# A change to a kernel

A Trainium2 kernel in Tile. Each change is traced through the code before it is run; then its result is given, and at the end why.

## The inputs

From the reference program:

~~~python
D_MODEL = 1024
BATCH = 1
SEQ = 1024
DEPTH = 1
N_MEM = 256
RWKV_HEAD = 64
RWKV_WIDTH = D_MODEL
RWKV_HEADS = RWKV_WIDTH // RWKV_HEAD
DECAY_LORA = 64
AAA_LORA = 64
VRES_LORA = 32
RWKV_GN_EPS = 64e-5
CONV_WIDTH = D_MODEL
CONV_KERNEL = 31
LN_EPS = 1e-5
MEM_HEADS = 4
MEM_WIDTH = D_MODEL
MEM_HEAD_DIM = MEM_WIDTH // MEM_HEADS
N_BRANCH = 3
RMS_EPS = 1e-6
SHIFT_SIZES = (RWKV_WIDTH, RWKV_WIDTH, RWKV_WIDTH, DECAY_LORA, AAA_LORA)
REST_SIZES = (RWKV_WIDTH, 2 * CONV_WIDTH, CONV_WIDTH, MEM_WIDTH, MEM_WIDTH, N_BRANCH * D_MODEL)
RWKV_SHIFT = sum(SHIFT_SIZES)
N_IN = RWKV_SHIFT + sum(REST_SIZES)
_first_inputs = first_inputs
_narrow_inputs = first_inputs
DEPTH_2 = 2
GLA_HEADS = 4
GLA_DK = 32
GLA_DV = 64
GLA_RANK = 16
GLA_GATE_TEMP = 16.0
DIFF_HEADS = 4
DIFF_HD = 64
DIFF_DV = 2 * DIFF_HD
HGRN_HEADS = 4
HGRN_DK = 64
HGRN_DV = 64
CHUNK = 16
Q_BLOCK = 128
ROPE_THETA = 10000.0
EPS = 1e-6
F_FLOOR = 1e-30
GLA_W = GLA_HEADS * GLA_DV
IN_W = sum(IN_SIZES)
def setup_inputs(seed=0):
    out = dict(first_inputs(seed))
    for name, value in second_inputs(seed + 1).items():
        if name != "x":
            out[name + "_2"] = value
    return out
def setup_inputs(seed=0):
    import zlib
    import numpy as np
    out = dict(_drawn_inputs(seed))
    spreads = {}
    factors = {'norm_pre_2': 2.986,
     'norm_post_2': 6.221,
     'gla_wa2_fwd_2': 7.369,
     'gla_ba_fwd_2': 8.0,
     'gla_wa2_bwd_2': 7.09,
     'gla_ba_bwd_2': 8.0,
     'gla_norm_2': 8.0,
     'diff_lq1_2': 8.0,
     'diff_lk1_2': 8.0,
     'diff_lq2_2': 6.663,
     'diff_lk2_2': 8.0,
     'diff_norm_2': 8.0,
     'hgrn_lb_logits_2': 7.618,
     'hgrn_norm_2': 8.0}
    for name, (base, spread) in spreads.items():
        noise = np.random.default_rng([zlib.crc32(name.encode()), seed]).standard_normal(out[name].shape)
        drawn = base * np.exp(spread * noise) if base else spread * noise
        out[name] = __import__('jax').numpy.asarray(drawn.astype(out[name].dtype))
    for name, factor in factors.items():
        out[name] = (out[name] * factor).astype(out[name].dtype)
    return out
~~~

## The kernel

This version passes the check below. Parts that the changes do not touch are left out, as marked.

~~~python
import math
from collections import deque
from contextlib import ExitStack, nullcontext
import numpy as np
import concourse.bass as bass
import concourse.tile as tile
from concourse import mybir
F32 = mybir.dt.float32
R32 = mybir.dt.float32r
BF16 = mybir.dt.bfloat16
U8 = mybir.dt.uint8
AF = mybir.ActivationFunctionType
ALU = mybir.AluOpType
AX = mybir.AxisListType
PSUM = bass.MemoryType.PSUM
DRAM = bass.MemoryType.DRAM
# ... lines 17 to 26 stand in the diff
PREP_AT = (9, 11, 13, 15, 17, 19)
KAP = math.exp(-0.5)
_VECS = [("g_norm", 8), ("mu_shift", 25), ("w0", 8), ("a0", 8), ("k_k", 8), ("k_a", 8), ("r_k", 8),
         ("gn_g", 8), ("gn_b", 8), ("b_glu", 16), ("b_dw", 8), ("ln_g", 8), ("ln_b", 8),
         ("b_proj_conv", 8), ("g_mem_norm", 8), ("g_final", 8), ("norm_pre_2", 16), ("norm_post_2", 16)]
VOFF, _o = {}, 0
for _n, _w in _VECS:
    VOFF[_n] = _o
    _o += _w
for _n, _w in [("w_dw", 248), ("gla_ba_f", 2), ("gla_ba_b", 2), ("gla_norm", 2), ("diff_norm", 2),
               ("hgrn_norm", 2), ("lb", 4), ("lq", 2), ("lk", 2)]:
# ... lines 38 to 63 left out
_MASKS = np.ascontiguousarray(np.concatenate([_C.pop(f"blk{h}") for h in (1, 2, 4, 8, 16, 32)], axis=1).astype(np.float32))
# ... lines 65 to 69 left out
def _rope():
# ... lines 71 to 74 left out
    fr = p % 16 + 16 * (p // 32)
    sg = np.where(p % 32 < 16, -1.0, 1.0)
    return np.ascontiguousarray(np.stack([np.cos(ang)[fr], sg[:, None] * np.sin(ang)[fr]], 1).astype(np.float32))
def pack(inp):
    f = np.ascontiguousarray
    A = {}
    A["consts"] = f(np.concatenate([a for a in _C.values()], axis=1).astype(np.float32))
# ... lines 82 to 94 left out
    for n, w in _VECS:
        cols.append(inp[n].reshape(w, 128).T)
    cols.append(inp["w_dw"][0].reshape(31, 8, 128).transpose(2, 1, 0).reshape(128, 248))
    gh = (np.array([0, 2, 1, 3])[:, None] * 32 + np.arange(32)[None, :]).reshape(-1)
    cols.append(inp["gla_ba_fwd_2"][:, gh].T)
    cols.append(inp["gla_ba_bwd_2"][:, gh].T)
    cols.append(np.concatenate([inp["gla_norm_2"]] * 2, axis=1).T)
    cols.append(inp["diff_norm_2"].T)
    cols.append(np.concatenate([inp["hgrn_norm_2"]] * 2, axis=1).T)
    cols.append(inp["hgrn_lb_logits_2"].reshape(4, 128).T)
    cols.append(np.concatenate([inp["diff_lq1_2"], inp["diff_lq2_2"]], axis=1).T)
    cols.append(np.concatenate([inp["diff_lk1_2"], inp["diff_lk2_2"]], axis=1).T)
    A["vecs"] = f(np.concatenate(cols, axis=1))
# ... lines 108 to 124 left out
GQ, GK, GV, GG, DQ, DK, DV, DG, HQ, HZF, HZB, HI, HG = 0, 1, 2, 4, 6, 10, 14, 18, 22, 24, 26, 28, 30
class Stream:
    def __init__(self, tc, items):
        self.tc, self.q, self.g = tc, deque(items), None
    def burst(self, n=1):
        while n and (self.g or self.q):
            if self.g is None:
                self.g = self.q.popleft()()
            if self.g is None or next(self.g, True):
                self.g = None
            else:
                n -= 1
    def feed(self, n, late=0):
        with self.tc.high_priority(offset=-late):
            while n > 0 and (self.g or self.q):
                if self.g is None:
                    self.g = self.q.popleft()()
                for _ in self.g or ():
                    pass
                self.g = None
                n -= 1
    def reach(self, left):
        while len(self.q) > left or (len(self.q) == left and self.g):
            self.burst()
class Kern:
    def __init__(self, tc, A, out):
        self.tc, self.nc, self.A, self.out = tc, tc.nc, A, out
        self.pinned, self.one_table, self.wlo_g, self.step = False, None, False, 4
        self.D = {}
# ... lines 154 to 161 left out
    def act(self, out, in_, func=AF.Copy, **kw):
        with self.tc.issue_after(self.one_table) if self.one_table and func in (AF.Ln, AF.Exp) else nullcontext():
            self.nc.scalar.activation(out=out, in_=in_, func=func, **kw)
    def tt(self, out, a, b, op, eng=None):
        (eng or self.nc.vector).tensor_tensor(out=out, in0=a, in1=b, op=op)
    def mul(self, out, a, b, eng=None):
        self.tt(out, a, b, ALU.mult, eng)
    def stt(self, out, a, s, b, op0, op1):
        self.nc.vector.scalar_tensor_tensor(out=out, in0=a, scalar=s, in1=b, op0=op0, op1=op1)
    def ts(self, out, a, s1, s2, op0=ALU.mult, op1=ALU.add, eng=None):
        (eng or self.nc.vector).tensor_scalar(out=out, in0=a, scalar1=s1, scalar2=s2, op0=op0, op1=op1)
    def lo(self, out, src, hi, eng=None):
        self.tt(out, src, hi.bitcast(F32), ALU.subtract, eng)
    def put(self, o, sl, src, eng=None):
        self.act(o[0][:, sl], src)
        self.lo(o[1][:, sl], src, o[0][:, sl], eng)
    def wtile(self, src, ks=range(8), keep=None):
        wp, r = self.wp, []
        for k in range(0, 8, 4):
# ... lines 181 to 183 left out
            raw = wp.tile([128, 4, 128], F32, tag="wraw", name="wraw", bufs=2)
            self.nc.sync.dma_start(out=raw, in_=src[:, k:k + 4])
            hi, lo = (wp.tile([128, 4, 128], R32, tag=t, name=t) if keep is None else keep(f"{t}{k}") for t in ("whi", "wlo"))
            self.act(hi, raw)
            self.lo(lo, raw, hi, self.nc.gpsimd if k and self.wlo_g else None)
            r += [(hi[:, i], lo[:, i]) for i in range(4)]
        return r
    def mm3(self, ps, w, act, sl, ks=range(8), ends=None):
        first, last = (0, 7) if ends is None else ends
        for k in ks:
            (hi, lo), (ah, al) = w[k], act[k]
            for i, (l, r) in enumerate(((hi, ah), (hi, al), (lo, ah))):
                self.mm(ps, l, r[:, sl], k == first and i == 0, k == last and i == 2)
    def pin(self, ins):
        if self.pinned:
            self.tc.keep_in_program_order(ins)
    def mm(self, out, lhsT, rhs, start=True, stop=True):
        self.pin(self.nc.tensor.matmul(out, lhsT=lhsT, rhs=rhs, start=start, stop=stop))
    def tr(self, out, in_):
        self.pin(self.nc.tensor.transpose(out, in_, self.C("ident")))
    def mm2(self, out, lhsT, rhs, start=True, stop=True):
        for h in HEADS:
            self.mm(out[h], lhsT[h], rhs[h], start, stop)
    def build(self, upto=("rwkv", "comb", "layer0", "out0", "layer1", "out1")):
        nc, tc = self.nc, self.tc
        with ExitStack() as es:
            self.cp = es.enter_context(self.tpool(name="cp", bufs=1))
            self.wp = es.enter_context(self.tpool(name="wp", bufs=3))
            self.dr = es.enter_context(self.tpool(name="dr", bufs=1, space=DRAM))
            self.const = self.cp.tile([128, NCONST], F32, name="const")
# ... lines 214 to 221 stand in the diff
            self.oka = self.derived("k_a", 0, 8, -1.0, 1.0)
            self.hbg = self.derived("b_glu", 8, 8, 0.5, 0.0)
            self.hln = self.derived("ln_g", 0, 16, 0.5, 0.0)
            with self.tpool(name="hp", bufs=1) as hp:
                self.hT = [(hp.tile([128, 1024], R32, name=f"hh{k}"), hp.tile([128, 1024], R32, name=f"hl{k}"))
                           for k in range(8)]
                if "rwkv" in upto:
                    self.rwkv()
                if "comb" in upto:
                    self.combine()
# ... lines 232 to 236 left out
    def start(self, main):
        nc = self.nc
        with (self.tpool(name="nx", bufs=1) as p, self.tpool(name="nxp", bufs=1, space=PSUM) as pp,
              self.tpool(name="nxm", bufs=1, side="right") as pr, self.tpool(name="nxq", bufs=2, space=PSUM) as pm):
# ... lines 241 to 244 left out
            for k in range(8):
                x = p.tile([128, 1024], F32, name=f"x{k}")
                nc.sync.dma_start(out=x, in_=self.A["xT"][:, k])
                xs.append(x)
                sq = p.tile([128, 1024], F32, tag="sq", bufs=2, name="sq")
                self.act(sq, x, AF.Square)
                for h, sl in self.halves():
                    self.mm(ss[h], self.C("ones"), sq[:, sl], k == 0, k == 7)
            rs = p.tile([128, 1024], F32, name="rs")
            for h, sl in self.halves():
# ... lines 255 to 257 left out
            for h, sl in self.halves():
                for k in range(8):
                    t = xs[k][:, sl]
                    self.stt(t, t, self.V("g_norm", k), rs[:, sl], ALU.mult, ALU.mult)
                    self.put(self.hT[k], sl, t, nc.vector if h else nc.gpsimd)
            kv = Stream(self.tc, [lambda j=j: self.mem_kv(j, mT, pm) for j in range(16)])
            kv.feed(KV)
            n = 0
            while kv.q:
                main.feed(1)
                kv.feed(2)
                n += 1
            main.feed(LEAD - n)
# ... lines 271 to 274 left out
    def eps(self, i):
        o, _ = COFF["eps"]
        return self.const[:, o + i:o + i + 1]
    def spill(self, name):
        if name not in self.D:
            self.D[name] = self.dr.tile([128, 1024], F32, name=name)
        return self.D[name]
    def project(self, wsrc, evac, dst=None, halves=(0, 1)):
        w = self.wtile(wsrc)
        for h in halves:
            sl = slice(h * 512, h * 512 + 512)
            ps = self.fl.tile([128, 512], F32, tag="fl", name="ps")
            for k in range(0, 8, self.step):
                self.mm3(ps, w, self.hT, sl, range(k, k + self.step))
                if k + self.step < 8:
# ... lines 290 to 294 left out
    def staged(self):
        return self.stg.tile([128, 512], F32, tag="st", name="st")
    def p_shift(self, j, dst=None, out=None):
        mu, om = self.V("mu_shift", j), self.omu[:, j:j + 1]
        last = self.stg.tile([128, 1], F32, tag="last", name="last", bufs=2)
        def evac(h, sl, ps):
            t = self.staged() if out is None else out[:, sl]
# ... lines 302 to 309 left out
    def p_silu(self, w, dst):
        def evac(h, sl, ps):
            t = self.staged()
# ... lines 313 to 316 left out
    def p_silu_le(self, w, dst, halves=(0, 1)):
# ... lines 318 to 345 left out
    def p_glu(self, i, dst):
        ts = []
        def gate(h, sl, ps):
# ... lines 349 to 358 left out
    def rwkv(self):
        nc, tc = self.nc, self.tc
        with ExitStack() as es, ExitStack() as es1:
# ... lines 362 to 365 left out
            p1 = self.r1 = es1.enter_context(self.tpool(name="r1", bufs=1, side="right"))
            p2, p3, p4 = self.r2, self.r3, self.r4 = pool("r2", 2), pool("r3", 3), pool("r4", 4)
# ... lines 368 to 380 left out
            left = bursts - taken
            for u, U in enumerate(units):
# ... lines 383 to 387 left out
                for s in range(STEPS):
# ... lines 389 to 400 left out
                    done = left * (u * STEPS + s) // (16 * STEPS)
# ... lines 402 to 459 left out
    def taps(self, i, h):
        nc, p1 = self.nc, self.r1
# ... lines 462 to 495 left out
        for n, _ in enumerate(self.unit_gram(units[0])):
# ... lines 497 to 499 left out
        for _ in prep:
            yield
        yield from self.unit_prep_end(units[1])
    def unit_prep(self, U):
        nc = self.nc
        pr, sl = U["pr"], U["sl"]
        p1, p2, p4, mmp, tp = self.r1, self.r2, self.r4, self.mmp, self.tp
# ... lines 507 to 517 left out
        zps = mmp.tile([128, 512], F32, tag="mm", name="zps")
# ... lines 519 to 523 left out
        aps = mmp.tile([128, 512], F32, tag="mm", name="aps")
# ... lines 525 to 542 left out
        self.act(ei, d, AF.Exp, scale=KAP)
# ... lines 544 to 548 left out
        self.act(sq, k, AF.Square, scale=self.V("k_k", pr))
        nps = mmp.tile([128, 512], F32, tag="mm", name="nps")
# ... lines 551 to 554 left out
        self.act(ri, ri, AF.Ln, scale=2.0 ** 16)
        self.act(ri, ri, AF.Exp, scale=-0.5, bias=self.eps(3))
# ... lines 557 to 560 left out
    def unit_prep_end(self, U):
# ... lines 562 to 564 left out
        for q in range(2):
            qs = slice(4 * q, 4 * q + 4)
            AR = self.r4.tile([128, 4, 128], F32, tag="AR", name="AR")
# ... lines 568 to 574 left out
        self.act(kp, av, AF.Identity, scale=self.V("k_a", pr), bias=self.oka[:, pr:pr + 1])
# ... lines 576 to 580 left out
        bps = self.mmp.tile([128, 512], F32, tag="mm", name="bps")
# ... lines 582 to 587 left out
    def unit_gram(self, U):
        nc = self.nc
        p1, p2, p4, tp = self.r1, self.r2, self.r4, self.tp
# ... lines 591 to 594 left out
        psum = lambda: tp.tile([128, 512], F32, tag="t", name="tps")
# ... lines 596 to 608 left out
        def grams(q, i):
            AR, n = U["AR"][q], 4 * q + i
            if i == 0:
# ... lines 612 to 615 left out
                MMs.append(p4.tile([128, 4, 2, 64], F32, tag="M", name="MM"))
            BK, MM = BKs[q], MMs[q]
# ... lines 618 to 623 left out
        def turned(q):
            bk = p4.tile([128, 2, 4, 64], F32, tag="bT", name="bk")
            tps = psum()
            for x in range(2):
                for i in range(2):
                    c0 = x * 256 + i * 128
                    self.tr(tps[:, c0:c0 + 128], BKs[q][:, x, 2 * i:2 * i + 2].rearrange("p n c -> p (n c)"))
            t5 = tps.rearrange("p (x n h c) -> p x n h c", x=2, n=2, h=2)
            for i, rows in enumerate(HEADS):
                for e, h in enumerate(HEADS):
                    self.act(bk[h, :, i::2], t5[rows, :, :, e])
            bks.append(bk)
        def values(q):
# ... lines 637 to 643 left out
            X, gKV = q4("X", p4), q4("gKV", p4)
# ... lines 645 to 710 left out
    def unit_chain(self, U, S):
        p2, p3 = self.r2, self.r3
        gN = U["gN"]
        yps = U["y"] = self.yp.tile([128, 512], F32, tag="y", name="yps")
        if S is not None:
            S1 = p3.tile([128, 64], F32, tag="S", name="S1")
            self.act(S1, S, scale=U["ecm"][:, 0:1])
            S = S1
        for n in range(8):
            q, i = divmod(n, 4)
            AR, X, gKV = U["AR"][q][:, i], U["X"][q][:, i], U["KV"][q][:, i]
# ... lines 722 to 740 left out
            Sn = p3.tile([128, 64], F32, tag="S", name="S")
            self.stt(Sn, c1[:, 128:192], gN[:, n:n + 1], gKV if first else gS, ALU.mult, ALU.add)
            self.mm2(ysl, SA, U["M"][q][:, i], first, True)
            S = U["S"] = Sn
# ... lines 745 to 749 left out
        pr, sl, bv, ys = U["pr"], U["sl"], U["bv"], U["ys"]
# ... lines 751 to 753 left out
        vps = self.mmp.tile([128, 512], F32, tag="mm", name="vps2")
        self.mm(vps, self.C("bones"), sq)
        yield
        self.act(sq, vps, AF.Ln, scale=1.0 / 64, bias=self.eps(1))
        self.act(sq, sq, AF.Exp, scale=-0.5)
        self.mul(ys, ys, sq)
        self.act(ys, ys, AF.Identity, scale=self.V("gn_g", pr), bias=self.V("gn_b", pr))
# ... lines 761 to 768 left out
    def halves(self):
        return [(h, slice(h * 512, h * 512 + 512)) for h in range(2)]
    def split_in(self, src, o, sl):
        r = self.staged()
        self.nc.sync.dma_start(out=r, in_=src[:, sl])
        self.put(o, sl, r)
# ... lines 775 to 783 left out
        for h, sl in self.halves():
# ... lines 785 to 789 left out
            ps = self.fl.tile([128, 512], F32, tag="fl", name="ps")
# ... lines 791 to 808 left out
        for _ in self.branch_tile(*args):
# ... lines 810 to 846 left out
        self.act(rs, rs, AF.Exp, scale=-0.5)
# ... lines 848 to 852 left out
    def mem_kv(self, i, mT, pp):
        j, v = divmod(i, 2)
        hd, e = divmod(j, 2)
        for n, shape in (f"mk{j}", [128, 256]), (f"mv{hd}", [128, 2, 256]):
            if n not in self.D:
                self.D[n] = self.dr.tile(shape, F32, name=n)
# ... lines 859 to 876 left out
    def mem(self, pool, O, burst, start):
        nc = self.nc
        p1, p2 = pool("m1", 1), pool("m2", 2)
        mmp, scp, ptp = pool("mmm", 2, space=PSUM), pool("msc", 2, space=PSUM), pool("mpt", 2, space=PSUM)
        def head(hd):
            kT, vm = [], p2.tile([128, 2, 2, 256], R32, tag="vm", name="vm")
            for e in range(2):
                r = self.staged()[:, 0:256]
                nc.sync.dma_start(out=r, in_=self.D[f"mk{2 * hd + e}"])
                kh, kl = (p1.tile([128, 256], R32, tag=t_, name=t_) for t_ in (f"kh{e}", f"kl{e}"))
# ... lines 887 to 904 left out
        def scores(q, kT, ts_):
# ... lines 906 to 914 left out
            P = p2.tile([128, 256], F32, tag="P", name="P")
# ... lines 916 to 935 left out
                ap = mmp.tile([128, 512], F32, tag="mm", name="ap")
# ... lines 937 to 945 left out
        self.pinned = True
        for i in range(32 + 3):
            if i < 32:
                hd, h, tt = i // 8, i // 4 % 2, i % 4
# ... lines 950 to 967 left out
        self.pinned = False
    def conv_ln(self, cl, sp):
        nc = self.nc
        hg, hb = self.hln[:, 0:8], self.hln[:, 8:16]
        f32 = lambda tag, **kw: cl.tile([128, 512], F32, tag=tag, name=tag, **kw)
        for h, sl in self.halves():
# ... lines 974 to 1007 left out
    def boundary(self, p2, sp, wout, Y, T, l, wk=None):
# ... lines 1009 to 1011 left out
        nxt = {None: 0, 0: 1, 1: None}[l]
        order = range(8) if l is None else LAST
        kept = {}
        for t0, t1 in ((0, 512), (512, 1024)) if l != 1 else CUT:
            sl = slice(t0, t1)
            tile_ = lambda tag, **kw: p2.tile([128, 512], F32, tag=tag, name=tag, **kw)[:, 0:t1 - t0]
            acc = [tile_(f"acc{i}", bufs=1) for i in range(2 if l is None else 1)]
            for j in range(8):
                w = kept.get(j) or self.wtile(wout[j], keep=None if wk is None or j < (2 if l else 2) else
                                              lambda t: wk.tile([128, 4, 128], R32, name=f"{t}{j}"))
                if wk is not None and j >= (2 if l else 2):
                    kept[j] = w
                ps = self.fl.tile([128, 512], F32, tag="fl", name="ps")[:, 0:t1 - t0]
                n = 0
                for k in order:
                    (hi, lo), (yh, yl) = w[k], Y[k]
                    for a, b in ((hi, yh), (hi, yl), (lo, yh)):
                        self.mm(ps, a, b[:, sl], n == 0, n == 23)
                        n += 1
                t = T[j][:, sl]
                if l is None:
                    x = tile_("raw")
                    nc.sync.dma_start(out=x, in_=self.A["xT"][:, j, sl])
                    self.tt(t, x, ps, ALU.add)
                else:
                    self.act(t, ps)
                for i in range(2 if l is None else 1):
                    sq = acc[i] if j == 0 else tile_("sq")
                    self.act(sq, t, AF.Square, scale=1.0 if i == 0 else self.V(g, g0 + j))
                    if j:
                        self.tt(acc[i], acc[i], sq, ALU.add, eng=nc.gpsimd)
            def rstd(a, name, scale=None):
                st = sp.tile([128, 512], F32, tag="st", name="st")[:, 0:t1 - t0]
                self.mm(st, self.C("ones"), a)
                r = tile_(name, bufs=1)
                src = st
                if scale is not None:
                    self.mul(r, st, scale)
                    self.mul(r, r, scale)
# ... lines 1051 to 1055 left out
            if l is None:
                r2 = rstd(acc[1], "r2", r1)
                for j in range(8):
                    t = T[j][:, sl]
                    self.stt(t, t, self.V(g, g0 + j), r1, ALU.mult, ALU.mult)
                    nc.sync.dma_start(out=self.d_x[j, :, sl], in_=t)
            else:
                a = tile_("acc1", bufs=1) if l == 0 else None
                for j in range(8):
                    t = T[j][:, sl]
                    x = tile_("raw")
                    nc.sync.dma_start(out=x, in_=self.d_x[j, :, sl])
                    self.stt(t, t, self.V(g, g0 + j), r1, ALU.mult, ALU.mult)
                    self.tt(t, t, x, ALU.add)
                    nc.sync.dma_start(out=self.d_x[j, :, sl] if l == 0 else self.out[j, :, sl], in_=t)
                    if l == 0:
                        sq = a if j == 0 else tile_("sq")
                        self.act(sq, t, AF.Square)
                        if j:
                            self.tt(a, a, sq, ALU.add, eng=nc.gpsimd)
                if l == 0:
                    r2 = rstd(a, "r2")
            if nxt is not None:
                for j in range(8):
                    t = T[j][:, sl]
                    self.stt(t, t, self.V("norm_pre_2", 8 * nxt + j), r2, ALU.mult, ALU.mult)
                    self.put(self.hT[j], sl, t)
    def layer_out(self, l):
        with ExitStack() as es:
            pool = lambda n, b, **kw: es.enter_context(self.tpool(name=n, bufs=b, **kw))
            self.logexp()
            p1, p2 = pool("e1", 1), pool("e2", 2)
            self.fl, sp = pool("efl", 2, space=PSUM), pool("est", 2, space=PSUM)
            T = [p1.tile([128, 1024], F32, name=f"t{j}") for j in range(8)]
            self.boundary(p2, sp, self.A["w_out_2"][l], self.hT, T, l, pool("ew", 1))
    def layer_stream(self, l):
        W = self.A["w_in_2"][l]
        P = lambda j, n, **kw: lambda **hs: self.p_func(W[j], self.spill(f"{n}_{l}"), **kw, **hs)
        S = lambda j, n: lambda **hs: self.p_silu_le(W[j], self.spill(f"{n}_{l}"), **hs)
        yield P(GQ, "s0q", scale=32.0 ** -0.5)
        yield P(GK, "s0k")
        yield lambda **hs: self.p_ga(l, **hs)
        for i, gates in enumerate((((GG, "g0"), (GG + 1, "g1")), ((HG, "g6"), (HG + 1, "g7")))):
            for n, j in (("z0", HZF), ("z1", HZB), ("q", HQ)):
                yield P(j + i, f"s{i + 1}{n}")
# ... lines 1101 to 1111 stand in the diff
        return t
    def layer(self, l):
        self.l = l
        with ExitStack() as es:
            self.logexp()
            stream = Stream(self.tc, self.layer_stream(l))
            with self.tpool(name="lfl", bufs=2, space=PSUM) as self.fl:
                first = [stream.q.popleft() for _ in range(FIRST)]
                for h in range(2):
                    for f in first:
                        for _ in f(halves=(h,)):
# ... lines 1123 to 1129 stand in the diff
        r = p.tile([128, 512], F32, tag="fr", name="fr", bufs=2)
        self.act(r, o, AF.Square)
        st = psum.tile([128, 512], F32, tag=tag, name="fst")
        self.mm(st, ones, r)
        self.act(r, st, AF.Ln, scale=inv, bias=self.eps(0))
        self.act(r, r, AF.Exp, scale=-0.5)
# ... lines 1136 to 1156 stand in the diff
                        self.act(Kd[c][me, sl], x[me])
                        self.act(Kd[c][ot, sl], x[me])
                        self.lo(kl[me, sl], x[me], Kd[c][me, sl])
                    else:
# ... lines 1161 to 1170 stand in the diff
            self.act(vt[:, 4 * h:4 * h + 4], tp.rearrange("p (n c) -> p n c", n=4))
        return vt
    def rope(self, pool, tags):
        r = [pool.tile([128, 1024], F32, tag=t, name="rope") for t in tags]
# ... lines 1175 to 1187 stand in the diff
                self.mul(lt[hs, e:e + 1], self.V("lq", l)[hs], self.V("lk", l)[hs])
            lps = opp.tile([128, 512], F32, tag="op", name="lps")
            self.mm(lps[:, 0:2], self.C("ones"), lt[:, 0:2])
            self.act(lt[:, 2:4], lps[:, 0:2], AF.Exp)
            self.tt(lt[:, 4:5], lt[:, 3:4], lt[:, 2:3], ALU.subtract)
            self.ts(lt[:, 5:6], lt[:, 4:5], 1.0, -li)
            nw = p1.tile([128, 1], F32, name="nw")
            self.ts(nw, self.V("diff_norm", l), 1.0 - li, 0.0)
            Qz = [[p1.tile([128, 128], R32, name=f"qz{s}{c}") for c in range(2)] for s in range(2)]
            for s in range(2):
# ... lines 1198 to 1200 left out
            def weights(Qs, Kd, kl, t0, D):
                P = []
                ts_, slot = slice(t0, t0 + 128), next(turn) % 2
                for c in range(2):
                    nc.gpsimd.tensor_copy(out=Qz[slot][c][HEADS[c]], in_=Qs[c][HEADS[c], ts_])
                for c in range(2):
                    sc = scp.tile([128, 1024], F32, tag="sc", name="sc")
                    for q, k, first in ((Qs[c][:, ts_], Kd[c], True), (Qz[slot][c], kl, False)):
                        for kb in range(2):
                            ks = slice(kb * 512, kb * 512 + 512)
                            self.mm(sc[:, ks], q, k[:, ks], first, not first)
                    nc.vector.reduce_max(out=D[:, c:c + 1], in_=sc, axis=AX.X, negate=True)
                    p = p3.tile([128, 1024], F32, tag="p", name="p")
                    self.act(p, sc, AF.Exp, bias=D[:, c:c + 1], accum_out=D[:, 2 + c:3 + c])
                    P.append(p)
                nc.vector.reciprocal(out=D[:, 4:6], in_=D[:, 2:4])
# ... lines 1217 to 1262 stand in the diff
        raw = self.wp.tile([128, 4, 128], F32, tag="wraw", name="wraw", bufs=2).rearrange("p a b -> p (a b)")
        self.nc.sync.dma_start(out=raw[:, 0:256], in_=self.A["w_ga"][l].rearrange("p k c -> p (k c)"))
        self.nc.sync.dma_start(out=raw[0:32, 256:512], in_=self.A["w_a2"][l])
        r3 = raw[:, 0:256].rearrange("p (k c) -> p k c", k=8)
        self.act(wh, r3)
        self.lo(wl, r3, wh)
        wa2 = self.staged()
        self.act(wa2[0:32, 0:256], raw[0:32, 256:512])
        dst = [self.spill(f"s0z{d}_{l}") for d in range(2)]
        for h in halves:
            sl = slice(h * 512, h * 512 + 512)
            ps = self.fl.tile([128, 512], F32, tag="fl", name="ps")
            w = [(wh[:, k], wl[:, k]) for k in range(8)]
            self.mm3(ps[0:32], w, self.hT, sl, range(4))
            yield
            self.mm3(ps[0:32], w, self.hT, sl, range(4, 8))
            ga = self.staged()
            self.act(ga[0:32], ps[0:32])
            for d in range(2):
                zp = self.fl.tile([128, 512], F32, tag="fl", name="zp")
                self.mm(zp, wa2[0:32, 128 * d:128 * d + 128], ga[0:32])
                x = self.staged()
# ... lines 1285 to 1287 left out
    def scans(self, l, stream):
        nc, tc = self.nc, self.tc
        with ExitStack() as es:
            pool = lambda n, b, **kw: es.enter_context(self.tpool(name="s" + n, bufs=b, **kw))
            p1, p2 = self.s1, self.s2 = pool("1", 1), pool("2", 2)
            self.s3 = pool("3", 3)
            self.fl, self.qt, self.qa, self.qo = (pool("fl", 2, space=PSUM), pool("t", 2, space=PSUM),
                                                 pool("a", 2, space=PSUM), pool("o", 2, space=PSUM))
            self.msk = p1.tile([128, 384], U8, name="msk")
            m = self.staged()[:, 0:384]
            nc.sync.dma_start(out=m, in_=self.A["masks"])
            nc.vector.tensor_copy(out=self.msk, in_=m)
            lb = self.lower_bounds(p1) if l else None
            count = iter(range(1000))
            def burst():
                if next(count) % SKIP:
                    stream.burst()
            self.rot = None
            left = len(stream.q)
            self.value_rows(stream, l)
            nxt = self.scan_prep(0, l, lb)
            stream.feed(PV)
            self.pinned = True
            for i in range(3):
                cur = nxt
# ... lines 1313 to 1327 stand in the diff
        for k in range(8):
            raw = self.wp.tile([128, 4, 128], F32, tag="wraw", name="wraw", bufs=2).rearrange("p a b -> p (a b)")
            nc.sync.dma_start(out=raw, in_=self.A["w_v2"][l, :, k])
            if k % 2 == 0:
                hi, lo = ((self.held(k, R32), self.held(k + 1, R32)) if k < 4 else
                          (self.s2.tile([128, 1024], R32, tag=t, name="vw") for t in ("u", "KT")))
            o = slice(512 * (k % 2), 512 * (k % 2) + 512)
            self.act(hi[:, o], raw)
            self.lo(lo[:, o], raw, hi[:, o])
            w.append((hi[:, o], lo[:, o]))
        rows = [self.dr.tile([128, 512], F32, name=f"sv{n}_{l}") for n in range(8)]
        self.D[f"sv_{l}"] = rows
        def tile(n):
            ts_ = slice(n * 128, n * 128 + 128)
            ps = self.fl.tile([128, 512], F32, tag="fl", name="ps")
            for k in range(8):
                (hi, lo), (ah, al) = w[k], self.hT[k]
                for i, (a, b) in enumerate(((ah, hi), (al, hi), (ah, lo))):
                    self.mm(ps, a[:, ts_], b, k == 0 and i == 0, k == 7 and i == 2)
                if k == 3:
                    yield
            t = self.staged()
            self.act(t, ps)
            nc.sync.dma_start(out=rows[n], in_=t)
            yield
        stream.q.extendleft([lambda n=n: tile(n) for n in reversed(range(8))])
# ... lines 1354 to 1356 left out
        self.act(e, e, AF.Exp, scale=-1.0)
        self.act(e, e, AF.Ln, bias=self.C("ones")[:, 0:1])
        return e
    def scan_prep(self, i, l, lb):
# ... lines 1361 to 1363 left out
        def ld(n, j):
            t = self.held(j)
            nc.sync.dma_start(out=t, in_=self.D[f"s{i}{n}_{l}"])
            return t
        I = dict(i=i, G=G, cells=[(slice(64 * e + g * dk, 64 * e + g * dk + dk), e, g) for g in range(G) for e in range(2)])
# ... lines 1369 to 1388 left out
    def lower_bounds(self, p1):
        o = VOFF["lb"]
        l0, l1 = self.vecs[:, o:o + 2], self.vecs[:, o + 2:o + 4]
        t = p1.tile([128, 8], F32, name="lbt")
        r = p1.tile([128, 4], F32, name="lb")
        m, e0, e1, s = (t[:, 2 * i:2 * i + 2] for i in range(4))
        self.tt(m, l0, l1, ALU.max)
        self.tt(e0, l0, m, ALU.subtract)
        self.tt(e1, l1, m, ALU.subtract)
        self.act(t[:, 2:6], t[:, 2:6], AF.Exp)
        self.tt(s, e0, e1, ALU.add)
        self.nc.vector.reciprocal(out=s, in_=s)
        self.mul(e0, e0, s)
        self.mul(e1, e1, s)
        self.tt(r[:, 0:2], e0, e1, ALU.add)
        self.tt(r[:, 0:2], r[:, 0:2], e0, ALU.subtract)
# ... lines 1405 to 1410 left out
    def scan_levels(self, I, burst):
        nc = self.nc
        p1, p2 = self.s1, self.s2
        G, cells, q, (kf, kb), (gf, gb) = I["G"], I["cells"], I["q"], I["k"], I["g"]
        T = lambda tag, pool: pool.tile([128, 1024], F32, tag=tag, name=tag)
        AT = [T(f"AT{g}", p1) for g in range(G)]
# ... lines 1417 to 1435 left out
        for li, hh in enumerate((1, 2, 4, 8, 16, 32)):
# ... lines 1437 to 1439 left out
            for d in range(2):
                t2 = tots[d].rearrange("p (b x) -> p b x", x=2)
                t = p1.tile([128, 512 if li % 2 == 0 else 256], F32, tag=f"tot{d}{li % 2}", name="tot")[:, 0:nb]
                self.mul(t, t2[:, :, 0], t2[:, :, 1])
                nt.append(t)
# ... lines 1445 to 1447 left out
            if hh == 1:
                self.mul(vw(QQ)[:, :, 0], vw(gb)[:, :, 0], vw(q)[:, :, 0])
                self.mul(vw(QQ)[:, :, 1], vw(gf)[:, :, 1], vw(q)[:, :, 1])
# ... lines 1451 to 1455 left out
            for arr, x, t in ((kf, 0, of[:, :, 1:2]), (kb, 1, ob[:, :, 0:1]), (gf, 1, of[:, :, 0:1]), (gb, 0, ob[:, :, 1:2])):
                self.mul(vw(arr)[:, :, x], vw(arr)[:, :, x], t.to_broadcast([128, nb, hh]))
            if hh == 1:
                self.mul(gf, gf, q)
                self.mul(gb, gb, q)
            tots = nt
        I.update(AT=AT, tots=tots)
    def scan_out(self, I, l, nw, burst):
        nc = self.nc
        p1, p2 = self.s1, self.s2
        G, cells, AT, Q = I["G"], I["cells"], I["AT"], I["g"]
        Vst = [p1.tile([128, 8, 128], F32, tag=f"Vst{g}", name="Vst") for g in range(G)]
        for g in range(G):
            c0 = 128 * (I["i"] + 1 if I["i"] else g)
            for n in range(8):
                nc.sync.dma_start(out=Vst[g][:, n], in_=self.D[f"sv_{l}"][n][:, c0:c0 + 128])
        sb = []
        for d in range(2):
            k = I["k"][d]
            ust = p2.tile([128, 64, 16], F32, tag="u", name="ust")
            KT = []
            for hb in range(2):
                kt = p2.tile([128, 4, 128], F32, tag="KT", name="KT")
                tp = self.qt.tile([128, 512], F32, tag="t", name="tp")
                for i in range(4):
                    n = 4 * hb + i
                    self.tr(tp[:, i * 128:i * 128 + 128], k[:, n * 128:n * 128 + 128])
                self.act(kt, tp.rearrange("p (n c) -> p n c", n=4))
                burst()
                KT.append(kt)
            up = [self.qt.tile([128, 512], F32, tag="t", name="up") for _ in range(2)]
            for g in range(G):
                for j, n, x, e in self.quads():
                    r, h = cells[2 * g + e][0], HEADS[x]
                    o = 64 * (7 - j if d else j)
                    self.mm(up[x][r, o:o + 64], KT[j // 4][h, j % 4, r], Vst[g][h, j, HEADS[e]])
            for x in range(2):
                self.act(ust[:, :, x ^ d::2], up[x].rearrange("p (n v) -> p v n", v=64))
                burst()
            df = p1.tile([128, 64, 16], F32, tag="e", name="df")
            dec = I["tots"][d].rearrange("p (o n) -> p o n", o=1)
            self.act(df, (dec if d == 0 else dec[:, :, ::-1]).to_broadcast([128, 64, 16]))
            nc.vector.memset(df[:, :, 0:1], 0.0)
            fl = lambda t: t.rearrange("p v n -> p (v n)")
            nc.vector.tensor_tensor_scan(out=fl(ust), data0=fl(df), data1=fl(ust), initial=0.0, op0=ALU.mult, op1=ALU.add)
            S = self.s3.tile([128, 16, 64], F32, tag="kk", name="S")
            self.act(S, ust.rearrange("p v n -> p n v"))
            sb.append(S)
        y0 = I["i"] + 5 if I["i"] else 0
        last = lambda: None
        for g in range(G):
            for hb in range(2):
                ops = [self.qo.tile([128, 512], F32, tag="o", name="ops") for _ in range(2)]
                part = lambda b, e, n: ops[b][HEADS[e], n % 8 * 64:n % 8 * 64 + 64]
                new = [True, True]
                for d, n0 in ((0, -1), (1, 14)):
                    for j, n, x, e in self.quads(4 * hb, 4 * hb + 4):
                        r, sn = cells[2 * g + e][0], n0 - n if d else n + n0
                        if 0 <= sn < 15:
                            self.mm(part(e, e, n), sb[d][r, sn], Q[d][r, n * 64:n * 64 + 64], new[e], False)
                            new[e] = False
                for j, n, x, e in self.quads(4 * hb, 4 * hb + 4):
                    h, c = HEADS[x], 512 * e + 64 * j
                    self.mm(part(x, e, n), Vst[g][h, j, HEADS[e]], AT[g][h, c:c + 64], x != e and j % 4 == 0, j % 4 == 3)
                o = p2.tile([128, 512], F32, tag="os", name="os")
                two = lambda t, e, x: t[HEADS[e]].rearrange("p (j x c) -> p j x c", x=2, c=64)[:, :, x]
                for e in range(2):
                    self.act(o[HEADS[e]], ops[e][HEADS[e]])
                    self.tt(two(o, e, 1 - e), two(o, e, 1 - e), two(ops[1 - e], e, 1 - e), ALU.add)
                burst()
                last()
# ... lines 1527 to 1533 stand in the diff
    return t.rearrange("p (n c) -> p n c", c=64)
def kernel(**inputs):
    import concourse.bacc as _bacc
    from concourse.bass_utils import run_bass_kernel_spmd as _run
    nc = _bacc.Bacc("TRN2", target_bir_lowering=False, num_devices=1)
    packed = pack({n: np.asarray(a) for n, a in inputs.items()})
    arrays, aps = {}, {}
    for name, a in packed.items():
        arrays[f"in_{name}_dram"] = a
        aps[name] = nc.dram_tensor(f"in_{name}_dram", a.shape, mybir.dt.from_np(a.dtype), kind="ExternalInput").ap()
# ... lines 1544 to 1549 left out
~~~

## The check

Each version is built for the chip and then run in the instruction-level simulator with its race detector on. The run must end, and the outputs must be finite and agree with the reference within bounds. A version can fail by a data race, a semaphore race, a deadlock, NaN or inf, wrong values, a read of memory that it has not written, or a refusal by the build. The simulator fills memory that was never written with NaN and refuses most reads of bytes that still belong to an earlier tile. Tile gives a tile its slot at its first write; tiles of one tag take their slots in the order in which the code first writes them, while other ready work may be reordered; a deadlock over slots is found when the kernel is built.

## Change 1, to the kernel above

~~~diff
--- before.py
+++ after.py
@@ -17,10 +17,11 @@
 PREP = 200
 KV, MB = 4, 2
 STEPS, LEAD, LEAD_IN = 24, 9, 72
-FIRST, SKIP, PV = 6, 14, 5
+FIRST, SKIP, PV = 6, 4, 5
 RL, CUT = 2, ((0, 512), (512, 768), (768, 1024))
 GT = 16
-NEED = 10
+NEED = dict(scan=18, qk=14, v=13, scans=8, heads=(5, 2), gates=(1, 0))
+LOOK = 2
 LAST = (0, 1, 6, 7, 2, 3, 4, 5)
 HEADS = (slice(0, 64), slice(64, 128))
 GRAM = (1, 0, 0, 1, 1, 1, 1, 1, 1, 1, 1, 1, 1, 1, 1, 1, 1, 0, 1, 0, 1, 0, 1, 0)
@@ -214,8 +215,9 @@
             nc.sync.dma_start(out=self.const, in_=self.A["consts"])
             self.vecs = self.cp.tile([128, NVEC], F32, name="vecs")
             nc.sync.dma_start(out=self.vecs, in_=self.A["vecs"])
-            for n in ("d_rwkv", "d_x", "d_y"):
+            for n in ("d_rwkv", "d_x"):
                 setattr(self, n, self.dr.tile([8, 128, 1024], F32, name=n))
+            self.d_y = [self.dr.tile([8, 128, 1024], F32, name=f"d_y{i}") for i in range(2)]
             self.stg = es.enter_context(self.tpool(name="st", bufs=3))
             self.omu = self.derived("mu_shift", 0, 25, -1.0, 1.0)
             self.hw0 = self.derived("w0", 0, 16, 0.5, 0.0)
@@ -1101,11 +1103,11 @@
             for j, n in gates:
                 yield S(j, n)
         for hd in range(4):
-            yield S(DG + hd, f"g{2 + hd}")
-        for hd in range(4):
             for n, j, sc in (("q", DQ, 0.125), ("k", DK, 1.0)):
                 yield lambda j=j + hd, n=f"d{hd}{n}_{l}", sc=sc: self.p_rope(W[j], self.spill(n), sc)
             yield P(DV + hd, f"d{hd}v")
+            for j in {1: (0, 1), 3: (2, 3)}.get(hd, ()):
+                yield S(DG + j, f"g{2 + j}")
     def load(self, pool, name, sl=slice(0, 1024), tag=None):
         t = pool.tile([128, sl.stop - sl.start], F32, tag=tag or name, name="ld")
         self.nc.sync.dma_start(out=t, in_=self.D[name][:, sl])
@@ -1123,7 +1125,7 @@
                             pass
             self.hq = es.enter_context(self.tpool(name="hq", bufs=2))
             self.scans(l, stream)
-            self.diff(l)
+            self.diff(l, stream)
     def held(self, i, dt=F32):
         return self.hq.tile([128, 1024], dt, tag=f"h{i}", name=f"h{i}")
     def finish_head(self, p, psum, tag, o, ones, inv, nw, gate, sl):
@@ -1136,21 +1138,27 @@
         self.stt(o, o, nw, r, ALU.mult, ALU.mult)
         g = self.load(p, gate, sl, "fg")
         self.mul(o, o, g)
+    def keep_out(self, p, o, j, sl):
+        hi, lo = p.tile([128, 512], F32, tag="fr", name="yhi", bufs=2).bitcast(R32), o.bitcast(R32)
+        self.act(hi, o)
+        self.lo(lo, o, hi)
+        for d, t in zip(self.d_y, (hi, lo)):
+            self.nc.sync.dma_start(out=d[j, :, sl], in_=t.bitcast(F32))
     def logexp(self):
         if self.one_table:
             return
         ld = self.tc.keep_in_program_order(self.nc.scalar.preload_act_table_set("natural_log_exp_and_others"))
         self.one_table = ld.ins
-    def diff_load(self, n, l, sl):
-        t = self.staged()
+    def diff_load(self, n, l, sl, pool):
+        t = pool.tile([128, 512], F32, tag="dl", name="dl") if pool else self.staged()
         self.nc.sync.dma_start(out=t, in_=self.D[f"d{n}_{l}"][:, sl])
         return t
-    def diff_qk(self, hd, l):
+    def diff_qk(self, hd, l, pool):
         nc = self.nc
         Qs, Kd, kl = [self.held(c, R32) for c in range(2)], [self.held(2 + c, R32) for c in range(2)], self.held(4, R32)
         for isk, n in ((1, "k"), (0, "q")):
             for h, sl in self.halves():
-                x = self.diff_load(f"{hd}{n}", l, sl)
+                x = self.diff_load(f"{hd}{n}", l, sl, pool)
                 for c in range(2):
                     me, ot = HEADS[c], HEADS[1 - c]
                     if isk:
@@ -1161,10 +1169,10 @@
                         self.act(Qs[c][me, sl], x[me])
                         self.lo(Qs[c][ot, sl], x[me], Qs[c][me, sl])
         return Qs, Kd, kl
-    def diff_v(self, hd, l, psum, tag):
+    def diff_v(self, hd, l, pool, psum, tag):
         vt = self.held(5).rearrange("p (n c) -> p n c", n=8)
         for h, sl in self.halves():
-            x = self.diff_load(f"{hd}v", l, sl)
+            x = self.diff_load(f"{hd}v", l, sl, pool)
             tp = psum.tile([128, 512], F32, tag=tag, name="tp")
             for i in range(4):
                 self.tr(tp[:, i * 128:i * 128 + 128], x[:, i * 128:i * 128 + 128])
@@ -1175,13 +1183,16 @@
         for i in range(2):
             self.nc.sync.dma_start(out=r[i], in_=self.A["rope"][:, i])
         return r
-    def diff(self, l):
+    def diff(self, l, stream):
         nc, tc = self.nc, self.tc
         li = 0.8 - 0.6 * math.exp(-0.3 * l)
         with ExitStack() as es:
             pool = lambda n, b, **kw: es.enter_context(self.tpool(name=n, bufs=b, **kw))
-            p1, p2, p3 = pool("d1", 1), pool("d2", 2), pool("d3", 5)
-            opp, wtp, scp = pool("dop", 1, space=PSUM), pool("dwt", 3, space=PSUM), pool("dsc", 2, space=PSUM)
+            p1, p2, p3 = pool("d1", 1), pool("d2", 2), pool("d3", 2 * LOOK + 2)
+            opp, wtp, scp = pool("dop", 1, space=PSUM), pool("dwt", 2, space=PSUM), pool("dsc", 2, space=PSUM)
+            self.fl = pool("dfl", 1, space=PSUM)
+            self.rot = self.rope(p1, ("rot0", "rot1"))
+            self.step, self.pinned = 2, True
             lt = p1.tile([128, 8], F32, name="lt")
             nc.vector.memset(lt, 0.0)
             for e, hs in enumerate(HEADS):
@@ -1217,46 +1228,99 @@
                 self.stt(D[:, 5:6], D[:, 5:6], lt[:, 5:6], D[:, 2:3], ALU.mult, ALU.mult)
                 self.stt(P[1], P[1], D[:, 5:6], P[0], ALU.mult, ALU.add)
                 return P[1]
-            def attend(hd, ops, half):
-                (Qs, Kd, kl), vt = ops
-                sl = slice(half * 512, half * 512 + 512)
-                o_ps = opp.tile([128, 4, 128], F32, tag="op", name="o_ps")
-                D = p2.tile([128, 4, 8], F32, tag="D", name="D")
-                for tt in range(4):
-                    p = weights(Qs, Kd, kl, half * 512 + tt * 128, D[:, tt])
-                    wT = p2.tile([128, 8, 128], F32, tag="wT", name="wT")
-                    for hb in range(2):
-                        wt = wtp.tile([128, 512], F32, tag="wt", name="wt")
-                        for i in range(4):
-                            kt = 4 * hb + i
-                            self.tr(wt[:, i * 128:i * 128 + 128], p[:, kt * 128:kt * 128 + 128])
-                        self.act(wT[:, 4 * hb:4 * hb + 4], wt.rearrange("p (n c) -> p n c", n=4))
-                    for kt in range(8):
-                        self.mm(o_ps[:, tt], wT[:, kt], vt[:, kt], kt == 0, kt == 7)
+            def turned(p):
+                wT = p2.tile([128, 8, 128], F32, tag="wT", name="wT")
+                for hb in range(2):
+                    wt = wtp.tile([128, 512], F32, tag="wt", name="wt")
+                    for i in range(4):
+                        kt = 4 * hb + i
+                        self.tr(wt[:, i * 128:i * 128 + 128], p[:, kt * 128:kt * 128 + 128])
+                    self.act(wT[:, 4 * hb:4 * hb + 4], wt.rearrange("p (n c) -> p n c", n=4))
+                return wT
+            four = lambda a: a.rearrange("p (n o) -> p n o", o=1).to_broadcast([128, 4, 128])
+            def normed(o_ps, D):
                 o = p2.tile([128, 4, 128], F32, tag="os", name="os")
+                q = p1.tile([128, 4, 128], F32, tag="oq", name="oq")
                 r = p2.tile([128, 8], F32, tag="or", name="or")
-                for tt in range(4):
-                    self.act(o[:, tt], o_ps[:, tt], AF.Square, scale=D[:, tt, 4:5], accum_out=r[:, tt:tt + 1])
+                self.mul(o, o_ps, four(D[:, :, 4]))
+                self.act(q, o, AF.Square)
+                nc.vector.reduce_sum(out=r[:, 0:4], in_=q, axis=AX.X)
                 self.act(r[:, 4:8], r[:, 0:4], AF.Ln, scale=1.0 / 128, bias=self.eps(0))
                 self.act(r[:, 4:8], r[:, 4:8], AF.Exp, scale=-0.5)
-                self.mul(r[:, 4:8], r[:, 4:8], D[:, :, 4])
-                self.mul(o, o_ps, r[:, 4:8].rearrange("p (n o) -> p n o", o=1).to_broadcast([128, 4, 128]))
+                self.mul(o, o, four(r[:, 4:8]), eng=nc.gpsimd)
+                return o
+            waits = []
+            def out(o, hd, sl):
                 tp = wtp.tile([128, 512], F32, tag="wt", name="otp")
                 for tt in range(4):
                     self.tr(tp[:, tt * 128:tt * 128 + 128], o[:, tt])
                 g = self.load(p2, f"g{2 + hd}_{l}", sl, "fg")
                 self.stt(g, tp, nw, g, ALU.mult, ALU.mult)
-                self.put(self.hT[2 + hd], sl, g)
-            nxt = self.head0
-            for hd in range(4):
-                cur = nxt
-                attend(hd, cur, 0)
-                for _, sl in self.halves():
-                    self.split_in(self.d_y[LAST[hd]], self.hT[LAST[hd]], sl)
-                if hd < 3:
+                if stream.q or stream.g:
+                    self.keep_out(p1, g, 2 + hd, sl)
+                    waits.append((2 + hd, sl))
+                else:
+                    self.put(self.hT[2 + hd], sl, g)
+            def kept():
+                for j, sl in [(j, sl) for j in LAST[:4] for _, sl in self.halves()] + waits:
+                    for d, t in zip(self.d_y, self.hT[j]):
+                        nc.sync.dma_start(out=t[:, sl].bitcast(F32), in_=d[j, :, sl])
+            cur = {0: self.head0}
+            Ds, P = {}, {}
+            def ahead(b):
+                hd, half, tt = b // 8, b // 4 % 2, b % 4
+                if tt == 0:
+                    Ds[b // 4] = p3.tile([128, 4, 8], F32, tag="D", name="D")
+                (Qs, Kd, kl), _ = cur[hd]
+                P[b] = weights(Qs, Kd, kl, half * 512 + tt * 128, Ds[b // 4][:, tt])
+            done, total = 0, 8 * NEED["scans"]
+            def share(n):
+                nonlocal done
+                while done < n and (stream.q or stream.g):
+                    stream.burst()
+                    done += 1
+            def reach(left):
+                nonlocal done
+                stream.reach(left)
+                done = max(done, total - 8 * left)
+            for b in range(LOOK):
+                ahead(b)
+                share(2 * b + 2)
+            pending = None
+            o_ps, held_back = None, True
+            for b in range(32):
+                hd, half, tt = b // 8, b // 4 % 2, b % 4
+                if b + LOOK < 32:
+                    ahead(b + LOOK)
+                goal = 4 + (b + 1) * 44 / 18 if b < 18 else 48 + 2 * (b - 17)
+                share((done + goal) / 2)
+                wT = turned(P.pop(b))
+                if pending and tt == 1:
+                    if pending[1] >= 2:
+                        reach(NEED["gates"][pending[1] - 2])
+                    out(*pending)
+                    pending = None
+                share(goal)
+                if tt == 0:
+                    o_ps = opp.tile([128, 4, 128], F32, tag="op", name="o_ps")
+                vt = cur[hd][1]
+                for kt in range(8):
+                    self.mm(o_ps[:, tt], wT[:, kt], vt[:, kt], kt == 0, kt == 7)
+                if tt == 3:
+                    pending = normed(o_ps, Ds[b // 4]), hd, slice(half * 512, half * 512 + 512)
+                if hd < 3 and b % 8 == 1:
+                    if hd:
+                        reach(NEED["heads"][hd - 1])
                     with tc.high_priority(offset=-PREP):
-                        nxt = self.diff_qk(hd + 1, l), self.diff_v(hd + 1, l, wtp, "wt")
-                attend(hd, cur, 1)
+                        nxt = self.diff_qk(hd + 1, l, p2)
+                elif hd < 3 and b % 8 == 2:
+                    with tc.high_priority(offset=-PREP):
+                        cur[hd + 1] = nxt, self.diff_v(hd + 1, l, p2, wtp, "wt")
+                if held_back and not (stream.q or stream.g):
+                    kept()
+                    held_back = False
+            out(*pending)
+            self.step, self.pinned = 4, False
     def p_ga(self, l, halves=(0, 1)):
         wh, wl = (self.wp.tile([128, 4, 128], R32, tag=t, name=t).rearrange("p a b -> p (a b)")[:, 0:256].rearrange(
             "p (k c) -> p k c", k=8) for t in ("whi", "wlo"))
@@ -1313,15 +1377,18 @@
                 self.scan_levels(cur, burst)
                 if i == 0:
                     stream.reach(left)
+                elif i == 1:
+                    stream.reach(NEED["scan"])
                 if i < 2:
                     nxt = self.scan_prep(i + 1, l, lb)
                 else:
-                    stream.reach(NEED)
-                    qk = self.diff_qk(0, l)
+                    stream.reach(NEED["qk"])
+                    qk = self.diff_qk(0, l, None)
                 self.scan_out(cur, l, self.V("hgrn_norm" if i else "gla_norm", l), burst)
+            stream.reach(NEED["v"])
+            self.head0 = qk, self.diff_v(0, l, None, self.qt, "t")
+            stream.reach(NEED["scans"])
             self.pinned = False
-            self.head0 = qk, self.diff_v(0, l, self.qt, "t")
-            stream.feed(1000)
     def value_rows(self, stream, l):
         nc = self.nc
         w = []
@@ -1527,7 +1594,7 @@
                 sl = slice(hb * 512, hb * 512 + 512)
                 def last(o=o, j=y0 + g, sl=sl):
                     self.finish_head(p1, self.qt, "t", o, self.C("bones"), 1.0 / 64, nw, f"g{j}_{l}", sl)
-                    nc.sync.dma_start(out=self.d_y[j, :, sl], in_=o)
+                    self.keep_out(p1, o, j, sl)
         burst()
         last()
 def c8(t):
~~~

### Trace

1. Hunks in order.
 - Constants: `SKIP` 14→4, `NEED` becomes a dict, `LOOK = 2`.
 - `d_y` becomes two DRAM tiles, one for hi and one for lo.
 - `layer_stream`: the `DG` gates move in among the head items.
 - `diff` receives the stream.
 - `keep_out`: new, uses tag `fr`, a float32r bitcast and two DMAs.
 - `diff_load`/`diff_qk`/`diff_v`: take a pool, tag `dl`.
 - `diff`: `d3` 5→6 bufs, `dwt` 3→2 banks, new `dfl` of 1 bank, `rot0`/`rot1`, `step` 2, pinned PE order, a 32-step pipeline, `kept()`.
 - `scans`: new `reach` points; the final `feed(1000)` goes.
 - `scan_out`: the head goes out through `keep_out`.

2. Stream order. GQ, GK, ga, s1z0, s1z1, s1q are the `FIRST` six. Left: g0, g1, s2z0, s2z1, s2q, g6, g7 (7), then q0 k0 v0, q1 k1 v1 g2 g3, q2 k2 v2, q3 k3 v3 g4 g5 (16). The total is 23.

3. `reach` points in `scans`. At i=0, `reach(left)` with 23 finishes the value rows. At i=1, `reach(18)` finishes 5 items, through s2q, which is just what `scan_prep(2)` loads. `reach(14)` finishes g6, g7, q0, k0 before `diff_qk(0)`. `reach(13)` adds v0 before `diff_v(0)`. `reach(8)` adds q1 k1 v1 g2 g3. The loop also drains a current generator (`len(self.q) == left and self.g`).

4. Are gates g0 and g1 written before `finish_head`, now that bursts are rarer? In `scan_out(0)` there are 8 burst calls in the d loop and one per (g, hb). The first real `last()` comes after 10 calls, at least 7 bursts at `SKIP` 4. A step-4 item looks like 4 bursts (two per half; part of `project` is left out). g0 is done by 4. g1's first half is read after 12 calls = 9 bursts, when 6 suffice; its second after 13 calls, at least 9, when 8 suffice. Anything the stream did in `scan_levels(0)` past the value rows adds slack. For i=1 the gate g6 is next in line after `reach(18)`, and at least 7 bursts precede its read. g7 precedes q0, so `reach(14)` covers it.

5. Readers in `diff`. b=1 and b=2 load head 1, done. b=9: `reach(5)` finishes q2 k2 v2. b=17: `reach(2)` finishes q3 k3 v3. The `out` of head 2 is at b=21 after `reach(1)`: g4. That of head 3 is at b=29 after `reach(0)`: g5. Names agree: `f"g{2 + hd}_{l}"` against `S(DG + j, f"g{2 + j}")`. Heads 0 and 1 use g2 and g3. Every load has its writer earlier in the trace.

6. hT hazard: stream matmuls still read all of hT while heads are finished. `out` writes hT only in the else of `if stream.q or stream.g`; otherwise `keep_out` and `waits`. `kept()` restores tiles 0, 1, 6, 7 and every waiting slice once the stream is empty. Could it overwrite a direct `put`? Slices in `waits` are only those spilled, so the sets are disjoint. Is it always called? At b=29 at the latest `reach(0)` empties q and g, and the end of that iteration calls it. The final `out(*pending)` takes the `put` branch. Stream readers are traced earlier, so the overwrite is ordered.

7. PSUM. 1 (`dop`) + 2 (`dwt`) + 4 (`dsc`, 4 KiB tiles ×2) + 1 (`dfl`) = 8 banks. A projection's accumulation stays open across other PE work, but alone in its bank; the Trainium skill's PSUM page says `first_mm` clears bits only in the written bank and quadrants. `o_ps[:, tt]` runs kt 0 to 7 without another group in that bank; finished columns keep their data.

8. Slots under pinned PE order. `weights(b+2)` takes `p` tiles 2b+4 and 2b+5; with 6 slots it is enough that 2b-2 and 2b-1 and all before them are free. The first ends at step b-1's `stt`, the second at `turned(b-1)`, both earlier. First trip: `ahead(0)`, `ahead(1)`, `ahead(2)` fill all six, and `turned(0)` frees one before `ahead(3)`. Last: b=29 runs `ahead(31)`. `op`: the next half's first matmul waits for `normed`'s product on VectorE, whose `os` slot was freed by the `out` two halves back. `wt` with 2: `otp` waits for a gate load whose matmuls are earlier. `fl` with 1: the next `ps` waits only for the evacuation of the last. The body of `p_rope` is left out; its table layout, with partners 16 apart inside 32 partitions, does not itself ask for a PE step.

9. Held tiles, 2 bufs per tag. At b=8·hd+1 head hd+1 takes head hd-1's slots; that head's Q/K were last read by `ahead(8hd-1)`, and its V at b=8hd-1. `cur[hd+1]` is set at b%8==2 and first used at b%8==6.

10. Arithmetic in `normed`: o = o_ps/sum0, squares summed over 128, Ln/Exp for the rsqrt, then the product. The old form multiplied both factors at once; equal. The GpSimd product has SBUF operands only. The VectorE product has one PSUM input. `D[:, :, 4]` with stride 8 splits with o=1 and broadcasts legally.

11. `keep_out`: ACT writes hi rounded to float32r, then VectorE writes lo in place over o, element for element. Both sides of each DMA are float32, so no cast; the DMA page of the Trainium skill notes a float32r destination would cast and need GpSimd. The bits come back identical. Whether the builder demands a rounding producer for a float32r matmul operand, the Trainium skill does not say; the stored bits are already rounded.

12. Space. Diff pools: d1 32+4+2048+8192 (rot)+2048 (`oq`)+4096 (`fr`) = 16,420; d2 8192+4096+64+4096+4096 = 20,544; d3 24,576+768 = 25,344. Sum 62,308 B. The scan pools, nested under the same outer pools, already hold at least 384+8192 (AT)+6144 (tot)+8192 (Vst)+4096 (e)+4096 (fr)+2048 (fg)+8192 (u)+8192 (KT)+4096 (os)+12288 (kk) = 65,920 B. The new sum is below one that fits.

13. Leftover state: `self.rot` is reloaded from `d1` before `diff` projects anything, and `self.fl` is replaced. `step` and `pinned` are reset at the end. Whether left-out lines use `d_y` or a scan pool inside `p_rope` is not visible.

14. No fault follows from the printed lines. The riskiest access is the write of hT in `diff` while projections still read it, closed by `if stream.q or stream.g:` and by `kept()` waiting for an empty stream. The residual risks are the float32r reload and unseen `p_rope` lines. The forecast is a pass.

Verdict before the run: it passes the check (chance of passing: 80 in 100).

### Result

The version passed the check. It also gave the right result on a Trainium2 chip.

## Why change 1 passed

A near version produced NaN or inf:

~~~text
NonfiniteError: g4_0_27443 has 65536 nan elements, 100%
~~~

From that version to this one:

~~~diff
--- before.py
+++ after.py
@@ -21,5 +21,5 @@
 RL, CUT = 2, ((0, 512), (512, 768), (768, 1024))
 GT = 16
-NEED = dict(scan=18, qk=14, v=13, scans=8, heads=(5, 2), gate=1)
+NEED = dict(scan=18, qk=14, v=13, scans=8, heads=(5, 2), gates=(1, 0))
 LOOK = 2
 LAST = (0, 1, 6, 7, 2, 3, 4, 5)
@@ -1280,4 +1280,8 @@
                     stream.burst()
                     done += 1
+            def reach(left):
+                nonlocal done
+                stream.reach(left)
+                done = max(done, total - 8 * left)
             for b in range(LOOK):
                 ahead(b)
@@ -1293,4 +1297,6 @@
                 wT = turned(P.pop(b))
                 if pending and tt == 1:
+                    if pending[1] >= 2:
+                        reach(NEED["gates"][pending[1] - 2])
                     out(*pending)
                     pending = None
@@ -1305,6 +1311,5 @@
                 if hd < 3 and b % 8 == 1:
                     if hd:
-                        stream.reach(NEED["heads"][hd - 1])
-                        done = max(done, total - 8 * len(stream.q))
+                        reach(NEED["heads"][hd - 1])
                     with tc.high_priority(offset=-PREP):
                         nxt = self.diff_qk(hd + 1, l, p2)
~~~

The easiest place to break is the gate load in `out`. This change moves the last two `DG` gates to the end of the stream and drops `stream.feed(1000)`, so g4 and g5 are projected while `diff` runs. `out` reads them by name from DRAM, and nothing here makes a load traced before its writer wait for that writer.

After `reach(2)` at b=17, g4 and g5 are still unfinished. A line that guards the read is `reach(NEED["gates"][pending[1] - 2])` before `out(*pending)`: `reach(1)` at b=21 makes sure that g4 is finished and `reach(0)` at b=29 that g5 is, though in this run both find that already done, since `done = max(done, total - 8 * left)` lets `share` go on.

The near version lacks it. There, after b=17, only `share` paces the stream. At b=17 `done` jumps to 56 (`total - 8 * len(stream.q)` with only g5 queued), which is also the goal at b=21, so `share` runs no burst before `out`, and g4 has had only the one with which `stream.reach(2)` ended.

Its message names `g4_0` with 65536 NaN, which is 128 × 512, one half of the layer-0 gate. That is likely the first half, read at b=21. One burst is too few: at step 2 a half takes four.

The rule comes from the code and the message: a load sees only what was written earlier in program order, and unwritten memory holds NaN.

The trace in hindsight. The forecast was right. Step 5 decided it: it matched each gate read in `diff` with the `reach` before it, including g4 at b=21 and g5 at b=29. One detail of step 8 is off: the `stt` that ends the first `p` tile is in `weights(b-1)`, which `ahead` traces at step b-3, not at step b-1; the slot is free sooner, so the conclusion stands. The counts recompute: 23 items, 62,308 B against 65,920 B, eight PSUM banks, six `p` slots. Step 4 rested on a guess, "looks like 4 bursts", since part of `project` and `p_silu_le` is left out. The near failure shows that such burst counts are thin support for a gate read, though g0, g1 and g6 came out right here. Step 8 on `p_rope` and step 13 on other uses of `d_y` rested on left-out lines. The pass settles these and the float32r reload of step 11, on the chip as well.

To carry over. When producers are spread as paced bursts between consumers, check that each DRAM load by name has a forced completion point of its writer before it in program order, not just a burst budget.
